# A change to a kernel

A Trainium2 kernel in Tile. Each change is traced through the code before it is run; then its result is given, and at the end why.

## The inputs

From the reference program:

~~~python
D_MODEL = 1024
BATCH = 1
SEQ = 256
DEPTH = 2
EXPAND = 2
WIDTH = EXPAND * D_MODEL
HEAD_DIM = 128
A_HEADS = WIDTH // HEAD_DIM
B_HEADS = WIDTH // HEAD_DIM
N_A = DEPTH // 2
N_B = DEPTH - N_A
CHUNK = 64
Q_BLOCK = 128
EPS = 1e-6
HEAD_DIM_2 = 64
A_HEADS_2 = 8
A_KV_HEADS = 2
A_WIDTH = A_HEADS_2 * HEAD_DIM_2
A_KV_WIDTH = A_KV_HEADS * HEAD_DIM_2
IDX_HEADS = 4
IDX_DIM = 64
IDX_SCALE = (IDX_HEADS * IDX_DIM) ** -0.5
TOPK_MAX = 256
POOL_WINDOWS = (2, 4, 8, 16)
POOL_GROUP = 128
POOL_WIDTH = POOL_GROUP * len(POOL_WINDOWS)
EVEN_MIX_WIDTH = A_WIDTH + POOL_WIDTH
EVEN_IN_COLS = A_WIDTH + 2 * A_KV_WIDTH + IDX_HEADS * IDX_DIM + IDX_DIM + IDX_HEADS + POOL_WIDTH
C_HEADS = 16
C_WIDTH = C_HEADS * HEAD_DIM_2
D_FF = -(-8 * D_MODEL // (3 * 256)) * 256
N_EVEN = (DEPTH + 1) // 2
N_ODD = DEPTH // 2
_drawn_inputs = setup_inputs
def setup_inputs(seed=0):
    out = dict(first_inputs(seed))
    for name, value in second_inputs(seed + 1).items():
        if name != "x":
            out[name + "_2"] = value
    return out
def setup_inputs(seed=0):
    import zlib
    import numpy as np
    out = dict(_drawn_inputs(seed))
    spreads = {}
    factors = {'norm_g': 4.352,
     'a_onorm_g': 6.526,
     'kv_mod_b': 7.15,
     'kv_norm_g': 8.0,
     'kv_fb': 3.01,
     'k_norm_g': 8.0,
     'b_q_norm_g': 8.0,
     'ev_q_norm_g_2': 5.831,
     'ev_k_norm_g_2': 8.0,
     'norm_ffn_g_2': 5.614,
     'ev_pool_scale_2': 5.528}
    for name, (base, spread) in spreads.items():
        noise = np.random.default_rng([zlib.crc32(name.encode()), seed]).standard_normal(out[name].shape)
        drawn = base * np.exp(spread * noise) if base else spread * noise
        out[name] = __import__('jax').numpy.asarray(drawn.astype(out[name].dtype))
    for name, factor in factors.items():
        out[name] = (out[name] * factor).astype(out[name].dtype)
    return out
~~~

## The kernel

This version passes the check below. Parts that the changes do not touch are left out, as marked.

~~~python
from collections import deque
import numpy as np
import concourse.bacc as bacc
import concourse.bass as bass
import concourse.tile as tile
from concourse import mybir
from concourse._compat import with_exitstack
from concourse.bass_utils import run_bass_kernel_spmd
F32 = mybir.dt.float32
F32R = mybir.dt.float32r
U32 = mybir.dt.uint32
AF = mybir.ActivationFunctionType
# ... lines 13 to 15 left out
T, D, W = 256, 1024, 2048
KD = D // 128
# ... lines 18 to 21 left out
EPS = 1e-6
# ... lines 23 to 28 left out
for _n, _w in (
    ("scale0", 8), ("shift0", 8), ("gate0", 8), ("scalekv", 8), ("shiftkv", 8),
    ("scale1", 8), ("shift1", 8), ("gate1", 8),
    ("g0", 8), ("gkv", 8), ("g1", 8), ("lb0", 16), ("lb1", 16), ("onorm", 16),
    ("kg", 1), ("qg", 1), ("mix0", 8), ("mix1", 8), ("ffn0", 8), ("ffn1", 8),
    ("evq", 1), ("evk", 1), ("pscale", 4), ("fb", 1),
):
    VEC[_n] = (sum(w for _, w in VEC.values()), _w)
NVEC = sum(w for _, w in VEC.values())
NADA = 64
# ... lines 39 to 45 stand in the diff
    spl_p = ctx.enter_context(tc.tile_pool(name="spl", bufs=3))
    big = ctx.enter_context(tc.tile_pool(name="big", bufs=1))
    tmp = ctx.enter_context(tc.tile_pool(name="tmp", bufs=1))
# ... lines 49 to 54 stand in the diff
            nc.sync.dma_start(out=t, in_=ap)
    def mark(label):
        mark.next = label
    mark.next = None
    def t2(tag, shape=(128, 512), bufs=None):
        room = {"D": 768, "Q": 544, "X": 768, "Z": 1280}.get(tag, 512)
        t = tmp.tile([128, room], F32, tag=tag, name=tag, bufs=bufs)[:, :int(np.prod(shape[1:]))]
        return t if len(shape) == 2 else t.rearrange("p (a b) -> p a b", a=shape[1])
    def ps(tag, bufs, shape=(128, 512)):
        return psum.tile(list(shape), F32, tag=tag, name="ps_" + tag, bufs=bufs)
    def gps():
        return ps("g", 4)
    def mm(o, l, r, start, stop_):
        i = pe.matmul(o, l, r, start=start, stop=stop_, skip_group_check=True)
        if mark.next:
            MARKS.append((i.ins.name, mark.next))
            mark.next = None
    def mm3(o, wh, wl, ah, al, first, last, weights_move=False):
        for n, (w, v) in enumerate(((wh, ah), (wh, al), (wl, ah))):
            l, r = (v, w) if weights_move else (w, v)
            mm(o, l, r, first and n == 0, last and n == 2)
    def f(x):
        return x.bitcast(F32)
    side = deque()
    def tick():
        for g in list(side):
            try:
                next(g)
            except StopIteration:
                side.remove(g)
# ... lines 85 to 87 left out
    class Stream:
# ... lines 89 to 92 left out
        def add(self, ap, n, ada=None):
            self.items.append((ap, n, ada))
# ... lines 95 to 99 left out
        def load(self, upto):
            while self.loaded <= min(upto, len(self.items) - 1):
                i = self.loaded
                ap, n, _ = self.items[i]
# ... lines 104 to 107 left out
        def do_split(self):
            i = self.split
            _, n, ada = self.items[i]
# ... lines 111 to 116 left out
            else:
# ... lines 118 to 120 left out
                dve.tensor_tensor(l[:, :n], t[:, :n], f(h)[:, :n], ALU.subtract)
# ... lines 122 to 131 left out
    ws = Stream()
    act.preload_act_table_set("natural_log_exp_and_others")
    vec = const.tile([128, NVEC], F32, name="vec")
    nc.sync.dma_start(out=vec, in_=a["vec"])
    xs = const.tile([128, KD, T], F32, name="xs")
    silu_c = tmp.tile([128, 1280], F32, tag="Z", name="silu_c", bufs=1)[:, 0:D]
    nc.scalar.dma_start(out=silu_c, in_=a["c"].to_broadcast([128, D]))
# ... lines 139 to 144 stand in the diff
    ada_acc = const.tile([128, NADA], F32, name="ada_acc")
    k_ada = 0
    for k in range(KD):
# ... lines 148 to 163 stand in the diff
    ws.add(a["wkw"], 544)
    for j in range(1, 6):
        ws.add(a["wev"][j], 2048)
    for j in range(4):
        ws.add(a["wevo"][j], 2048)
    for l in range(2):
# ... lines 170 to 173 left out
                ws.add(a["wodo"][j], 2048)
        for j in range(22):
            ws.add(a["wf"][l, j], 2048)
        for j in range(16):
# ... lines 178 to 183 stand in the diff
    pool.memset(seg, 1.0)
    pool.memset(seg.rearrange("p (c s) -> p c s", s=CHUNK)[:, :, 0:1], 0.0)
    ws.load(1)
    def silu_of(dst, z, e):
        act.activation(e, z, AF.Exp, scale=-1.0)
        act.activation(e, e, AF.Ln, bias=1.0)
        act.activation(e, e, AF.Exp, scale=-1.0)
        dve.tensor_tensor(dst, z, e, ALU.mult)
    ctmp = [t2("A"), t2("B")]
# ... lines 193 to 195 left out
    def rstd_ps(p, r, d, n=512, lnscale=None):
        act.activation(r, p, AF.Ln, bias=eps, scale=1.0 / d)
        if lnscale is None:
            act.activation(r, r, AF.Exp, scale=-0.5)
        else:
            act.activation(r, r, AF.Exp, scale=-0.5, bias=lnscale)
    lb = const.tile([128, NH], F32, name="lb")
    oml = const.tile([128, NH], F32, name="oml")
    lnk = const.tile([128, NH], F32, name="lnk")
    lt = const.tile([128, 3, NH], F32, name="lt")
    dve.tensor_tensor(lt[:, 2], V("lb0", 0, 16), V("lb1", 0, 16), ALU.max)
    dve.tensor_tensor(lt[:, 0], V("lb0", 0, 16), lt[:, 2], ALU.subtract)
    dve.tensor_tensor(lt[:, 1], V("lb1", 0, 16), lt[:, 2], ALU.subtract)
    act.activation(lt[:, 0:2], lt[:, 0:2], AF.Exp)
    dve.tensor_tensor(lt[:, 2], lt[:, 0], lt[:, 1], ALU.add)
    dve.reciprocal(lt[:, 2], lt[:, 2])
# ... lines 212 to 226 stand in the diff
        return h, l
    class Norm:
        def __init__(self, gain=None):
            self.gain = gain
            self.ssq = small.tile([128, T], F32, tag="ssq", name="ssq")
            self.n = 0
            if gain:
                self.h, self.l = new_a()
        def add(self, n):
            v = xs[:, n]
            if self.gain:
                g = V(self.gain, n)
                act.activation(self.h[:, n], v, AF.Identity, scale=g)
                dve.scalar_tensor_tensor(self.l[:, n], v, g, f(self.h)[:, n], ALU.mult, ALU.subtract)
            if self.n == 0:
                act.activation(self.ssq, v, AF.Square)
# ... lines 243 to 259 stand in the diff
        else:
            dve.scalar_tensor_tensor(xs[:, n], acc, gate[:, n:n + 1], xs[:, n], ALU.mult, ALU.add)
    def ada_cols(name, base, n, step):
        t = const.tile([128, n], F32, name="ada_" + name)
        dve.tensor_tensor(t, ada_acc[:, base:base + step * n].rearrange("p (k s) -> p k s", s=step)[:, :, 0], V(name, 0, n), ALU.add)
        return t
    def stream_f(h, l, p, act_h, act_l, ncols=256, k0=0, nk=KD):
        hv = h[:, :nk * ncols].rearrange("p (k n) -> p k n", n=ncols)
        lv = l[:, :nk * ncols].rearrange("p (k n) -> p k n", n=ncols)
        for k in range(nk):
            for n in range(0, ncols, 128):
                m = min(128, ncols - n)
                mm3(p[:m, 2 * n:2 * n + T], hv[:, k, n:n + m], lv[:, k, n:n + m], act_h[:, k], act_l[:, k], k == 0 and n == 0, k == nk - 1)
    def stream_t(h, l, p, act_h, act_l, c0=0, cw=256, ncols=256):
        hv = h[:, :KD * ncols].rearrange("p (k n) -> p k n", n=ncols)
        lv = l[:, :KD * ncols].rearrange("p (k n) -> p k n", n=ncols)
        for k in range(KD):
            for t in range(2):
                s = slice(128 * t, 128 * t + 128)
                mm3(p[:, cw * t:cw * (t + 1)], hv[:, k, c0:c0 + cw], lv[:, k, c0:c0 + cw], act_h[:, k, s], act_l[:, k, s], k == 0 and t == 0, k == KD - 1, weights_move=True)
    def out_proj(nk, oh, ol, done):
# ... lines 281 to 284 left out
        for c in range(nch - tail):
            h, l = ws.take()
            for kk in range(2):
                k = 2 * c + kk
                for n in range(KD):
                    s = slice(1024 * kk + 128 * n, 1024 * kk + 128 * n + 128)
                    mm3(acc[n], h[:, s], l[:, s], oh(k), ol(k), k == 0 and n % 2 == 0, False)
            tick()
        drain()
        last = [ws.take(c) for c in range(tail)]
        for n in (0, 2, 4, 6, 1, 3, 5, 7):
            for c in range(tail):
                for kk in range(2):
                    k = 2 * (nch - tail + c) + kk
                    h, l = last[c]
                    s = slice(1024 * kk + 128 * n, 1024 * kk + 128 * n + 128)
                    mm3(acc[n], h[:, s], l[:, s], oh(k), ol(k), False, k == nk - 1)
            done(n, acc[n])
    def finish_now():
        for n in range(KD):
            nc.sync.dma_start(out=out[:, n], in_=xs[:, n])
    p = ps("m", 1)
# ... lines 307 to 314 stand in the diff
    def modulated(k, r, scl, shf, h, l):
        t = small.tile([128, T], F32, tag="sq", name="hk")
        dve.scalar_tensor_tensor(t, xs[:, k], scl[:, k:k + 1], r, ALU.mult, ALU.mult)
        act.activation(t, t, AF.Identity, bias=shf[:, k:k + 1])
        act.activation(h[:, k], t, AF.Copy)
        dve.tensor_tensor(l[:, k], t, f(h)[:, k], ALU.subtract)
    att_ps = [ps("s", 2), ps("s", 2)]
    att_sb = const.tile([128, 2, 2, 384], F32, name="att_sb")
    pool.memset(att_sb, 0.0)
    for t in att_ps:
        dve.memset(t[64:128, 0:64], 0.0)
# ... lines 326 to 348 stand in the diff
        dve.tensor_tensor(c4(B), c4(A), bl.to_broadcast([128, 8, CHUNK]), ALU.subtract)
        st.update(A=A, B=B, C=Cc, D=Dd)
        return st
    def hgrn_head_b(j, st, pq):
        A, B, Cc, Dd = st["A"], st["B"], st["C"], st["D"]
        act.activation(Cc, Dd, AF.Exp)
        Q, X = t2("Q"), t2("X", (128, 2, 384))
        dve.tensor_tensor(Q, pq, Cc, ALU.mult)
        for h in range(2):
            s = slice(T * h, T * h + T)
            b = lnk[:, 2 * j + h:2 * j + h + 1]
            act.activation(A[:, s], A[:, s], AF.Exp, scale=-1.0, bias=b)
            act.activation(B[:, s], B[:, s], AF.Exp, scale=-1.0, bias=b)
        Qv = Q.rearrange("p (h c s) -> p h c s", h=2, s=CHUNK)
        dl = Cc.rearrange("p (h c s) -> p h c s", h=2, s=CHUNK)[:, :, :, CHUNK - 1:CHUNK]
# ... lines 364 to 368 left out
        st.update(Q=Q, X=X)
    def hgrn_rest(j, st, pv):
        A, B, Q, X = st["A"], st["B"], st["Q"], st["X"]
# ... lines 372 to 398 left out
    def head_norm(j, st, po):
        sq = t2("E")
        act.activation(sq, po, AF.Square)
        yield
        pm = ps("m", 1)
        mm(pm, ones, sq, True, True)
        rr = t2("F")
        rstd_ps(pm, rr, 128.0)
        on = t2("E")
        dve.tensor_tensor(on, po, rr, ALU.mult)
        dve.tensor_tensor(on, on, st["G"], ALU.mult)
        yield
        split_o(oh, ol, 2 * j, on)
    def split_o(h, l, k, v):
        act.copy(h[:, k:k + 2].rearrange("p k t -> p (k t)"), v)
        dve.tensor_tensor(l[:, k:k + 2].rearrange("p k t -> p (k t)"), v, f(h)[:, k:k + 2].rearrange("p k t -> p (k t)"), ALU.subtract)
    def gate_of(j, pg, gain):
        e, g = t2("C"), t2("G", bufs=2)
        act.activation(e, pg, AF.Exp, scale=-1.0)
        act.activation(e, e, AF.Ln, bias=1.0)
        act.activation(e, e, AF.Exp, scale=-1.0)
        if gain:
            for h in range(2):
                s = slice(T * h, T * h + T)
                dve.scalar_tensor_tensor(g[:, s], pg[:, s], V("onorm", 2 * j + h), e[:, s], ALU.mult, ALU.mult)
        else:
            dve.tensor_tensor(g, pg, e, ALU.mult)
# ... lines 426 to 432 stand in the diff
        h, l = ws.take()
        dve.scalar_tensor_tensor(scl0[:, k:k + 1], ada_acc[:, 2 * k:2 * k + 1], 1.0, V("scale0", k), ALU.add, ALU.add)
        dve.tensor_tensor(scl0[:, k:k + 1], scl0[:, k:k + 1], V("g0", k), ALU.mult)
        dve.tensor_tensor(shf0[:, k:k + 1], ada_acc[:, 2 * k + 1:2 * k + 2], V("shift0", k), ALU.add)
        modulated(k, r, scl0, shf0, hh, hl)
        for i, p in enumerate((pfz, pq, pv, pg)):
            for n in range(2):
                if i == 2:
                    s = slice(128 * n, 128 * n + 128)
                    mm3(p[:, 256 * n:256 * n + 256], h[:, 512:768], l[:, 512:768], hh[:, k, s], hl[:, k, s], k == 0 and n == 0, k == KD - 1, weights_move=True)
                else:
                    c = slice(256 * i + 128 * n, 256 * i + 128 * n + 128)
                    mm3(p[:, 256 * n:256 * n + 256], h[:, c], l[:, c], hh[:, k], hl[:, k], k == 0 and n == 0, k == KD - 1)
# ... lines 446 to 449 left out
    st = hgrn_head_a(0, pfz)
# ... lines 451 to 460 left out
    for j in range(1, 8):
        p = gps()
        h, l = ws.take()
        stream_f(h, l, p, hh, hl)
        st = hgrn_head_a(j, p)
        tick()
        p = gps()
        h, l = ws.take()
        stream_f(h, l, p, hh, hl)
        hgrn_head_b(j, st, p)
        tick()
        p = gps()
        h, l = ws.take()
        stream_t(h, l, p, hh, hl)
        rest = hgrn_rest(j, st, p)
        tick()
        p = gps()
        h, l = ws.take()
        stream_f(h, l, p, hh, hl)
        side.append(rest)
        tick()
# ... lines 482 to 496 stand in the diff
        nrm.add(n)
    out_proj(NH, lambda k: oh[:, k], lambda k: ol[:, k], done0)
    dump("oh", f(oh))
    dump("ol", f(ol))
# ... lines 501 to 507 stand in the diff
        modulated(k, r, sckv, shkv, kvh, kvl)
    for k in range(KD):
        modulated(k, r, sc1, sh1, hh, hl)
    wh, wl = ws.take()
    pf = ps("m", 1)
    for k in range(KD):
        s = slice(16 * k, 16 * k + 16)
        mm3(pf[:16, :T], wh[:, s], wl[:, s], kvh[:, k], kvl[:, k], k == 0, k == KD - 1)
    F = t2("F")[:16, 0:T]
    fe = t2("E")[:16].rearrange("p (a t) -> p a t", a=2)
    act.activation(fe[:, 0], pf[:16, :T], AF.Identity, bias=V("fb")[:16])
    act.activation(fe[:, 1], fe[:, 0], AF.Abs)
    act.activation(fe[:, 1], fe[:, 1], AF.Exp, scale=-1.0)
# ... lines 521 to 540 stand in the diff
        dve.tensor_reduce(mx[:, :, 1], sc[:, :, 128:384], AX.X, ALU.max, negate=True)
        for h in range(nheads):
# ... lines 543 to 562 stand in the diff
            pS = ps("s", 2)
# ... lines 564 to 574 stand in the diff
            pt = ps("s", 2)
            transposed(sc, h, pt)
            pts.append(pt)
        pT = att_sb[:, j % 2]
        for h in range(2):
            act.copy(pT[:, h], pts[h][:, 0:384])
        yield
        po = ps("o", 1)
        for h in range(2):
            s = slice(T * h, T * h + T)
            vh = slice(128 * h, 128 * h + 128)
            mm(po[:, s], v[:, 0, vh], pT[:, h, 0:256], True, False)
            mm(po[:, T * h + 128:T * h + T], v[:, 1, vh], pT[:, h, 256:384], False, True)
        on = t2("E")
        dve.tensor_tensor(on, po, st["G"], ALU.mult)
# ... lines 590 to 618 stand in the diff
            for b in range(2):
                pe.transpose(pt[:, 16 * b:16 * b + 16], F[:, 128 * b:128 * b + 128], C("ident")[:16, :16])
            dve.tensor_copy(Ft.rearrange("p b h -> p (b h)"), pt[:, 0:32])
        tick()
        h, l = ws.take()
        p = gps()
        stream_f(h, l, p, hh, hl)
        side.append(fox_queries(j, st, p))
        tick()
        h, l = ws.take()
        p = gps()
        stream_t(h, l, p, kvh, kvl)
        st["v"] = t2("Vv", (128, 2, 256), bufs=2)
        act.copy(st["v"], p.rearrange("p (t c) -> p t c", t=2))
        tick()
# ... lines 634 to 642 stand in the diff
        nrm.add(n)
    out_proj(NH, lambda k: oh[:, k], lambda k: ol[:, k], done1)
    if stop == "l1":
        return finish_now()
    def head_out(k, po):
        act.copy(oh[:, k], po[:, 0:T])
        dve.tensor_tensor(ol[:, k], po[:, 0:T], f(oh)[:, k], ALU.subtract)
    def pv64(po, v, vc, pT, h):
        ro = slice(64 * h, 64 * h + 64)
        mm(po[ro, 0:T], v[:, 0, vc:vc + 64], pT[:, h, 0:256], True, False)
        mm(po[ro, 128:T], v[:, 1, vc:vc + 64], pT[:, h, 256:384], False, True)
    def bc2(x):
        return x[:, None, :].to_broadcast([x.shape[0], 2, T])
    def h2(x):
        return x.rearrange("p (h t) -> p h t", h=2)
    mark("even")
    ah, al = nrm.h, nrm.l
    kz = t2("Z", (128, 1280))[:, 0:1024].rearrange("p (g h t) -> p g h t", g=2, h=2)
    pool.memset(kz[64:128, :, 0], 0.0)
    pool.memset(kz[0:64, :, 1], 0.0)
    poolw = t2("D")
    nc.scalar.dma_start(out=poolw, in_=a["poolw"])
    oh = big.tile([128, NH, T], F32R, name="oh")
    ol = big.tile([128, NH, T], F32R, name="ol")
# ... lines 667 to 676 stand in the diff
    ki = t2("Q", (128, 2, T))
    pool.memset(ki[64:128, 0], 0.0)
    pool.memset(ki[0:64, 1], 0.0)
    wi = small.tile([128, 2, 4], F32, tag="wi", name="wi")
# ... lines 681 to 695 stand in the diff
            pS = ps("s", 2)
            q0 = T * (h // 2)
# ... lines 698 to 704 stand in the diff
                else:
                    dve.scalar_tensor_tensor(score[:, s], work[:, s], w, score[:, s], ALU.mult, ALU.add)
        dve.tensor_tensor(work, score, C("MB"), ALU.add)
        m8 = small.tile([128, 8], F32, tag="m8", name="m8")
        w1, w0 = work[:, 128:384], work[64:128, 0:128]
        for i in range(8):
            dve.max(m8, w1)
            dve.match_replace(w1, m8, w1, TAKEN)
            if i == 3:
                yield
        yield
# ... lines 716 to 718 left out
        yield
        dve.tensor_scalar(sb[:, 128:384], w1, -2.0e38, FAR, ALU.is_gt, ALU.mult)
        pool.memset(sb[0:64, 0:128], 0.0)
        dve.tensor_scalar(sb[64:128, 0:128], w0, -2.0e38, FAR, ALU.is_gt, ALU.mult)
        dve.tensor_tensor(sb, sb, C("MB"), ALU.add)
    sel = select()
# ... lines 725 to 765 stand in the diff
        q = qn[j // 2][:, T * (j % 2):T * (j % 2) + T]
        sc = t2("X", (128, 2, 384))
        for h in range(2):
# ... lines 769 to 776 stand in the diff
        for h in range(2):
            pt = ps("s", 2)
            transposed(sc, h, pt)
            act.copy(pT[:, h], pt[:, 0:384])
        yield
        po = ps("o", 1)
# ... lines 783 to 785 left out
    def dsa_all():
        while sel in side:
            yield
        for j in range(4):
            yield from dsa(j)
    side.append(dsa_all())
    def pooled(i, u):
        pl = t2("B")
# ... lines 794 to 801 left out
            dve.tensor_tensor(c[:, 16:32], e, C("rc")[:, 16 * g:16 * g + 16], ALU.mult)
# ... lines 803 to 805 left out
        for n in range(2):
            g = 2 * i + n
            pm = ps("m", 1)
# ... lines 809 to 814 left out
    for j in range(2):
# ... lines 816 to 821 left out
        tick()
    mark("even_out")
    tick()
    nrm = Norm("ffn0")
    def done_plain(n, acc):
        residual(n, acc)
        nrm.add(n)
# ... lines 829 to 831 left out
    def ffn(nrm, layer):
        ah, al = nrm.h, nrm.l
        oh = big.tile([128, NH, T], F32R, name="oh")
        ol = big.tile([128, NH, T], F32R, name="ol")
        xh, xl = new_a()
        r = None
        def part(j):
            if 2 * j < NH:
# ... lines 840 to 854 stand in the diff
            dve.tensor_tensor(pl, h2(m), f(ph), ALU.subtract)
        for j in range(11):
            h, l = ws.take()
# ... lines 858 to 864 stand in the diff
            stream_f(h, l, p3, ah, al)
            side.append(half(j, p1, p3))
            tick()
        tick()
        for n in range(KD):
            p = gps()
            for i in range(2):
                h, l = ws.take()
                for kk in range(11):
                    k = 11 * i + kk
                    s = slice(128 * kk, 128 * kk + 128)
                    ph, pl = part(k // 2)
                    mm3(p[:, 0:T], h[:, s], l[:, s], ph[:, k % 2], pl[:, k % 2], k == 0, k == KF - 1)
                drain()
            yield n, p[:, 0:T]
    mark("ffn0")
    nxt = Norm("mix1")
    for n, acc in ffn(nrm, 0):
        residual(n, acc)
        nxt.add(n)
    nrm = nxt
# ... lines 886 to 891 stand in the diff
    pool.memset(kz[0:64, :, 1], 0.0)
    oh = big.tile([128, NH, T], F32R, name="oh")
    ol = big.tile([128, NH, T], F32R, name="ol")
    def rev(x):
        return bass.AP(tensor=x.tensor, offset=x.offset + 383, ap=[x.ap[0], [-1, 384]])
    def stick(g, i, q, v):
        X = t2("X", (128, 2, 384))
        Y = t2("D", (128, 2, 384))
        pS = [ps("s", 2) for _ in range(2)]
        for h in range(2):
            mm(pS[h][:, 0:128], q[:, T * i:T * i + 128], kz[:, i, h, 0:128], True, True)
            mm(pS[h][:, 128:384], q[:, T * i + 128:T * i + 256], kz[:, i, h], True, True)
        for h in range(2):
            act.activation(X[:, h], pS[h][:, 0:384], AF.Abs)
        act.activation(X, X, AF.Exp, scale=-1.0)
        act.activation(X, X, AF.Ln, bias=1.0)
        for h in range(2):
            dve.scalar_tensor_tensor(X[:, h], pS[h][:, 0:384], 0.0, X[:, h], ALU.max, ALU.add)
        for h in range(2):
            dve.tensor_tensor_scan(rev(Y[:, h]), rev(C("SM")), rev(X[:, h]), 0.0, ALU.mult, ALU.add)
            dve.tensor_tensor(Y[:, h], pS[h][:, 0:384], Y[:, h], ALU.subtract)
        act.activation(Y, Y, AF.Exp)
        yield
        pT = att_sb[:, i]
        for h in range(2):
            pt = ps("s", 2)
            transposed(Y, h, pt)
            dve.tensor_tensor(pT[:, h], pt[:, 0:384], C("MT"), ALU.mult)
        yield
        po = ps("o", 1)
        for h in range(2):
            pv64(po, v, 128 * i + 64 * h, pT, h)
        head_out(2 * g + i, po)
    for g in range(4):
        h, l = ws.take()
# ... lines 927 to 934 stand in the diff
        h, l = ws.take()
        p = gps()
        stream_f(h, l, p, ah, al)
        for rows, hf in ((lo, 0), (hi, 1)):
            dve.tensor_tensor(kz[rows, :, hf], h2(p)[rows], bc2(r[rows]), ALU.mult)
        tick()
        h, l = ws.take()
        p = gps()
        stream_t(h, l, p, ah, al)
        v = t2("Vv", (128, 2, 256), bufs=2)
        for b in range(2):
            act.activation(v[:, b], p[:, T * b:T * b + T], AF.Identity, scale=rt[:, b:b + 1])
        side.append(stick(g, 0, q, v))
        tick()
        side.append(stick(g, 1, q, v))
    mark("odd_out")
    nrm = Norm("ffn1")
# ... lines 952 to 958 left out
def _constants():
# ... lines 960 to 964 left out
    ident = np.eye(128)
    blk = (p // 64 == np.arange(128)[None, :] // 64) * 1.0
# ... lines 967 to 970 left out
    sm = (key <= query - 2) * 1.0
    mt = (tk < tq) * 1.0
    pos = np.arange(1, 17)
    rc = np.concatenate([1.0 / np.minimum(pos, w) for w in (2, 4, 8, 16)])[None, :] + np.zeros((128, 1))
    return np.ascontiguousarray(np.concatenate([ident, blk, mb, mi, sm, mt, rc], axis=1).astype(np.float32))
def _layout(i):
    A = {}
# ... lines 978 to 984 left out
    parts = dict(
        shift0=cols(mb[0][:D]), scale0=cols(mb[0][D:2 * D]), gate0=cols(mb[0][2 * D:]),
        shiftkv=cols(kvb[:D]), scalekv=cols(kvb[D:]),
        shift1=cols(mb[1][:D]), scale1=cols(mb[1][D:2 * D]), gate1=cols(mb[1][2 * D:]),
        g0=cols(ng[0]), gkv=cols(i["kv_norm_g"]), g1=cols(ng[1]),
        lb0=cols(i["a_lb_logits"][0]), lb1=cols(i["a_lb_logits"][1]), onorm=cols(i["a_onorm_g"][0]),
        kg=cols(i["k_norm_g"]), qg=cols(i["b_q_norm_g"][0]),
        mix0=cols(i["norm_mix_g_2"][0]), mix1=cols(i["norm_mix_g_2"][1]),
        ffn0=cols(i["norm_ffn_g_2"][0]), ffn1=cols(i["norm_ffn_g_2"][1]),
        evq=cols(np.tile(i["ev_q_norm_g_2"][0], 2)), evk=cols(np.tile(i["ev_k_norm_g_2"][0], 2)),
# ... lines 995 to 1013 left out
    def rows(w):
# ... lines 1015 to 1048 left out
~~~

## The check

Each version is built for the chip and then run in the instruction-level simulator with its race detector on. The run must end, and the outputs must be finite and agree with the reference within bounds. A version can fail by a data race, a semaphore race, a deadlock, NaN or inf, wrong values, a read of memory that it has not written, or a refusal by the build. The simulator fills memory that was never written with NaN and refuses most reads of bytes that still belong to an earlier tile. Tile gives a tile its slot at its first write; tiles of one tag take their slots in the order in which the code first writes them, while other ready work may be reordered; a deadlock over slots is found when the kernel is built.

## Change 1, to the kernel above

~~~diff
--- before.py
+++ after.py
@@ -39,7 +39,6 @@
 @with_exitstack
 def hybrid_kernel(ctx, tc, a, out, stop=None):
     nc = tc.nc
-    ctx.enter_context(tc.manual_schedule())
     pe, dve, act, pool = nc.tensor, nc.vector, nc.scalar, nc.gpsimd
     const = ctx.enter_context(tc.tile_pool(name="const", bufs=1))
     raw_p = ctx.enter_context(tc.tile_pool(name="raw", bufs=4))
@@ -49,6 +48,7 @@
     small = ctx.enter_context(tc.tile_pool(name="small", bufs=2))
     dram = ctx.enter_context(tc.tile_pool(name="dram", bufs=1, space=bass.MemoryType.DRAM))
     psum = ctx.enter_context(tc.tile_pool(name="ps", bufs=1, space=PSUM))
+    BLK = ((0, slice(0, 128), 128), (1, slice(128, 384), 256))
     def dump(name, ap):
         if DBG:
             t = nc.dram_tensor("dbg_" + name, ap.shape, F32, kind="ExternalOutput").ap()
@@ -139,6 +139,7 @@
     nc.sync.dma_start(out=xs, in_=a["x"])
     CW = a["cst"].shape[1]
     cst = const.tile([128, CW], F32, name="cst")
+    nc.scalar.dma_start(out=cst, in_=a["cst"])
     def V(name, i=0, n=1):
         o, w = VEC[name]
         return vec[:, o + i:o + i + n]
@@ -148,16 +149,23 @@
         ws.add(a["ada"][k], 2048, ada=2 * k)
         ws.add(a["wa0"][k], 1024)
     k_ada = 8
+    def add_ada():
+        nonlocal k_ada
+        ws.add(a["ada"][k_ada], 2048, ada=2 * k_ada)
+        k_ada += 1
     for j in range(28):
         ws.add(a["wa"][j], 2048)
-        if j >= 2 and k_ada < 32:
-            ws.add(a["ada"][k_ada], 2048, ada=2 * k_ada)
-            k_ada += 1
+        if j >= 2 and j % 2 == 0 and k_ada < 21:
+            add_ada()
     for j in range(8):
         ws.add(a["wao"][j], 2048)
+        if k_ada < 28:
+            add_ada()
     ws.add(a["wfl"], 128)
     for j in range(32):
         ws.add(a["wb"][j], 2048)
+        if j >= 8 and k_ada < 32:
+            add_ada()
     for j in range(8):
         ws.add(a["wbo"][j], 2048)
     ws.add(a["wev"][0], 2048)
@@ -178,6 +186,8 @@
             ws.add(a["wf2"][l, j], 1408)
     ones = const.tile([128, 128], F32, name="ones")
     eps = const.tile([128, 1], F32, name="eps")
+    mhalf = const.tile([128, 16], F32, name="mhalf")
+    pool.memset(mhalf, -0.5)
     seg = const.tile([128, 512], F32, name="seg")
     pool.memset(ones, 1.0)
     pool.memset(eps, EPS)
@@ -212,15 +222,27 @@
     dve.tensor_tensor(lb, lt[:, 0], lt[:, 2], ALU.mult)
     dve.tensor_scalar(oml, lb, -1.0, 1.0, ALU.mult, ALU.add)
     act.activation(lnk, oml, AF.Ln)
-    def sumsq_ps(src):
+    def C(name):
+        o = {"ident": 0, "blk": 128, "MB": 256, "MI": 640, "SM": 1024, "MT": 1408, "rc": 1792}[name]
+        w = {"ident": 128, "blk": 128, "MB": 384, "MI": 384, "SM": 384, "MT": 384, "rc": 64}[name]
+        return cst[:, o:o + w]
+    def rsqrt_small(m, n):
+        pool.tensor_tensor(m, m, mhalf[:, :n], ALU.pow)
+    def stream_r(p, both=True):
+        rt = small.tile([128, 2], F32, tag="rt", name="rt")
+        dve.tensor_scalar(rt, p[:, 0:2], 1.0 / D, EPS, ALU.mult, ALU.add)
+        rsqrt_small(rt, 2)
+        dg = small.tile([128, T], F32, tag="sq", name="dg")
+        for b in range(2):
+            dve.tensor_scalar(dg[:, 128 * b:128 * b + 128], C("ident"), rt[:, b:b + 1], None, ALU.mult)
         p = ps("m", 1)
-        for k, s in enumerate(src):
-            mm(p[:, :T], ones, s, k == 0, k == len(src) - 1)
-        return p
-    def new_r(p):
+        mm(p[:, :T], ones, dg, True, True)
         r = small.tile([128, T], F32, tag="r", name="r")
-        rstd_ps(p[:, :T], r, float(D))
-        return r
+        dve.tensor_copy(r, p[:, :T])
+        return r, rt
+    def token_sums(p, src, first, last):
+        for b in range(2):
+            mm(p[:, b:b + 1], src[:, 128 * b:128 * b + 128], ones[:, 0:1], first and b == 0, last)
     def new_a():
         h = big.tile([128, KD, T], F32R, tag="ah", name="ah", bufs=2)
         l = big.tile([128, KD, T], F32R, tag="al", name="al", bufs=2)
@@ -243,17 +265,15 @@
             else:
                 q = small.tile([128, T], F32, tag="sq", name="sq")
                 act.activation(q, v, AF.Square)
-                dve.tensor_tensor(self.ssq, self.ssq, q, ALU.add)
+                if self.n < KD - 1:
+                    dve.tensor_tensor(self.ssq, self.ssq, q, ALU.add)
+                self.last = q
             self.n += 1
         def r(self):
-            return new_r(sumsq_ps([self.ssq]))
-        def r_tok(self):
             p = ps("m", 1)
-            for i in range(2):
-                mm(p[:, i:i + 1], self.ssq[:, 128 * i:128 * i + 128], ones[:, 0:1], True, True)
-            r = small.tile([128, 2], F32, tag="rt", name="rt")
-            rstd_ps(p[:, 0:2], r, float(D))
-            return r
+            token_sums(p, self.ssq, True, False)
+            token_sums(p, self.last, False, True)
+            return stream_r(p)
     def residual(n, acc, gate=None):
         if gate is None:
             dve.tensor_tensor(xs[:, n], acc, xs[:, n], ALU.add)
@@ -307,8 +327,8 @@
     for k in range(KD):
         q = small.tile([128, T], F32, tag="sq", name="sq")
         act.activation(q, xs[:, k], AF.Square)
-        mm(p[:, :T], ones, q, k == 0, k == KD - 1)
-    r = new_r(p)
+        token_sums(p, q, k == 0, k == KD - 1)
+    r, _ = stream_r(p)
     hh, hl = new_a()
     scl0 = const.tile([128, KD], F32, name="scl0")
     shf0 = const.tile([128, KD], F32, name="shf0")
@@ -326,23 +346,20 @@
         dve.memset(t[64:128, 256:320], 0.0)
     oh = big.tile([128, NH, T], F32R, name="oh")
     ol = big.tile([128, NH, T], F32R, name="ol")
-    def C(name):
-        o = {"ident": 0, "blk": 128, "MB": 256, "MI": 640, "SM": 1024, "MT": 1408, "rc": 1792}[name]
-        w = {"ident": 128, "blk": 128, "MB": 384, "MI": 384, "SM": 384, "MT": 384, "rc": 64}[name]
-        return cst[:, o:o + w]
     def c4(x):
         return x.rearrange("p (c s) -> p c s", s=CHUNK)
     def hgrn_head_a(j, pfz):
         st = {}
         A, B, Cc, Dd = t2("A"), t2("B"), t2("C"), t2("D")
-        dve.tensor_scalar(A, pfz, -80.0, None, ALU.max)
-        act.activation(B, A, AF.Exp, scale=-1.0)
+        act.activation(B, pfz, AF.Abs)
+        act.activation(B, B, AF.Exp, scale=-1.0)
         act.activation(B, B, AF.Ln, bias=1.0)
-        act.activation(Cc, B, AF.Exp, scale=-1.0)
+        dve.scalar_tensor_tensor(A, pfz, 0.0, B, ALU.max, ALU.add)
+        dve.scalar_tensor_tensor(B, pfz, 0.0, B, ALU.min, ALU.subtract)
+        act.activation(Cc, B, AF.Exp)
         for h in range(2):
             s = slice(T * h, T * h + T)
             act.activation(Cc[:, s], Cc[:, s], AF.Ln, scale=oml[:, 2 * j + h:2 * j + h + 1], bias=lb[:, 2 * j + h:2 * j + h + 1])
-        dve.tensor_tensor(A, A, B, ALU.add)
         dve.tensor_tensor_scan(Dd, seg, Cc, 0.0, ALU.mult, ALU.add)
         dve.tensor_tensor(A, A, Dd, ALU.add)
         bl = c4(Dd)[:, :, CHUNK - 1:CHUNK]
@@ -426,7 +443,6 @@
         return g
     mark("hgrn")
     ws.ensure(3)
-    nc.scalar.dma_start(out=cst[:, :CW], in_=a["cst"])
     pfz, pq, pv, pg = gps(), gps(), gps(), gps()
     dump("r", r)
     for k in range(KD):
@@ -482,15 +498,6 @@
         st["G"] = gate_of(j, p, True)
     mark("hgrn_out")
     gate0 = ada_cols("gate0", 16, 8, 1)
-    shkv = ada_cols("shiftkv", 25, 8, 2)
-    sckv = ada_cols("scalekv", 24, 8, 2)
-    dve.tensor_scalar(sckv, sckv, 1.0, None, ALU.add)
-    dve.tensor_tensor(sckv, sckv, V("gkv", 0, 8), ALU.mult)
-    sh1 = ada_cols("shift1", 41, 8, 2)
-    sc1 = ada_cols("scale1", 40, 8, 2)
-    dve.tensor_scalar(sc1, sc1, 1.0, None, ALU.add)
-    dve.tensor_tensor(sc1, sc1, V("g1", 0, 8), ALU.mult)
-    gate1 = ada_cols("gate1", 56, 8, 1)
     nrm = Norm()
     def done0(n, acc):
         residual(n, acc, gate0)
@@ -501,7 +508,15 @@
     if stop == "l0":
         return finish_now()
     mark("fox")
-    r = nrm.r()
+    shkv = ada_cols("shiftkv", 25, 8, 2)
+    sckv = ada_cols("scalekv", 24, 8, 2)
+    dve.tensor_scalar(sckv, sckv, 1.0, None, ALU.add)
+    dve.tensor_tensor(sckv, sckv, V("gkv", 0, 8), ALU.mult)
+    sh1 = ada_cols("shift1", 41, 8, 2)
+    sc1 = ada_cols("scale1", 40, 8, 2)
+    dve.tensor_scalar(sc1, sc1, 1.0, None, ALU.add)
+    dve.tensor_tensor(sc1, sc1, V("g1", 0, 8), ALU.mult)
+    r, _ = nrm.r()
     kvh, kvl = new_a()
     hh, hl = new_a()
     for k in range(KD):
@@ -521,20 +536,14 @@
     act.activation(fe[:, 1], fe[:, 1], AF.Ln, bias=1.0)
     dve.scalar_tensor_tensor(fe[:, 1], fe[:, 0], 0.0, fe[:, 1], ALU.min, ALU.subtract)
     one16 = ones[:16, 0:1].to_broadcast([16, T])
+    dve.tensor_scalar(fe[:, 1], fe[:, 1], -1.0, None, ALU.mult)
     dve.tensor_tensor_scan(F, one16, fe[:, 1], 0.0, ALU.mult, ALU.add)
     Fd = dram.tile([16, T], F32, name="Fd")
     nc.scalar.dma_start(out=Fd, in_=F)
     Ft = const.tile([128, 2, 16], F32, name="Ft")
-    kscale = float(128.0 ** -0.5)
-    lnks = const.tile([128, 1], F32, name="lnks")
-    pool.memset(lnks, float(np.log(kscale)))
-    def fox_norm(p, sq, gain, dst, lnscale=None):
-        pm = ps("m", 1)
-        mm(pm, ones, sq, True, True)
-        rr = t2("F")
-        rstd_ps(pm, rr, 128.0, lnscale=lnscale)
-        dve.scalar_tensor_tensor(dst, p, V(gain), rr, ALU.mult, ALU.mult)
-    def softmax(sc, heads, bias_of, nheads=2):
+    qkg = const.tile([128, 1], F32, name="qkg")
+    dve.tensor_tensor(qkg, V("qg"), V("kg"), ALU.mult)
+    def softmax(sc, nheads=2):
         mx = small.tile([128, nheads, 2], F32, tag="mx", name="mx")
         sm = small.tile([128, nheads, 2], F32, tag="sm", name="sm")
         dve.tensor_reduce(mx[:, :, 0], sc[:, :, 0:128], AX.X, ALU.max, negate=True)
@@ -543,20 +552,20 @@
             for b, s in ((0, slice(0, 128)), (1, slice(128, 384))):
                 act.activation(sc[:, h, s], sc[:, h, s], AF.Exp, bias=mx[:, h, b:b + 1], accum_out=sm[:, h, b:b + 1])
         return sm
-    def normalize(sc, sm, nheads=2):
+    def normalize(sc, sm, nheads=2, by=1.0):
         dve.reciprocal(sm, sm)
         for h in range(nheads):
             for b, s in ((0, slice(0, 128)), (1, slice(128, 384))):
-                dve.tensor_scalar(sc[:, h, s], sc[:, h, s], sm[:, h, b:b + 1], None, ALU.mult)
+                dve.tensor_scalar(sc[:, h, s], sc[:, h, s], sm[:, h, b:b + 1], by, ALU.mult, ALU.mult)
     def transposed(sc, h, pt):
         for i in range(3):
             pe.transpose(pt[:, 128 * i:128 * i + 128], sc[:, h, 128 * i:128 * i + 128], C("ident"))
     def fox_rest(j, st):
-        kn, qn, v, Fb = st["kn"], st["qn"], st["v"], st["Fb"]
-        NF = st["NF"]
-        for h in range(2):
-            pool.tensor_tensor(NF[:, h, 0:128], C("MB")[:, 0:128], Fb[:, h, 0:128], ALU.subtract)
-            pool.tensor_tensor(NF[:, h, 128:384], C("MB")[:, 128:384], Fb[:, h], ALU.subtract)
+        kn, qn, v, rq, NF, Fb = (st[x] for x in ("kn", "qn", "v", "rq", "NF", "Fb"))
+        for h in range(2):
+            for b, s, w in BLK:
+                dve.scalar_tensor_tensor(
+                    NF[:, h, s], Fb[:, h, 0:w], Ft[:, b, 2 * j + h:2 * j + h + 1], C("MB")[:, s], ALU.subtract, ALU.add)
         yield
         sc = t2("X", (128, 2, 384))
         for h in range(2):
@@ -564,11 +573,11 @@
             q0 = T * h
             mm(pS[:, 0:128], qn[:, q0:q0 + 128], kn[:, q0:q0 + 128], True, True)
             mm(pS[:, 128:384], qn[:, q0 + 128:q0 + 256], kn[:, q0:q0 + 256], True, True)
-            for b, s in ((0, slice(0, 128)), (1, slice(128, 384))):
-                dve.scalar_tensor_tensor(sc[:, h, s], pS[:, s], Ft[:, b, 2 * j + h:2 * j + h + 1], NF[:, h, s], ALU.add, ALU.add)
-        yield
-        sm = softmax(sc, None, None)
-        normalize(sc, sm)
+            for b, s, _ in BLK:
+                dve.scalar_tensor_tensor(sc[:, h, s], pS[:, s], rq[:, 2 * h + b:2 * h + b + 1], NF[:, h, s], ALU.mult, ALU.add)
+        yield
+        sm = softmax(sc)
+        normalize(sc, sm, by=0.5)
         yield
         pts = []
         for h in range(2):
@@ -590,29 +599,54 @@
         yield
         split_o(oh, ol, 2 * j, on)
     def fox_keys(j, st, p):
-        sq = t2("A")
-        act.activation(sq, p, AF.Square)
-        yield
+        sq, ss = t2("A"), small.tile([128, 4], F32, tag="ssk", name="ssk")
+        for i in range(4):
+            s = slice(128 * i, 128 * i + 128)
+            act.activation(sq[:, s], p[:, s], AF.Square, accum_out=ss[:, i:i + 1])
+        dve.tensor_scalar(ss, ss, 1.0 / 128, EPS, ALU.mult, ALU.add)
+        rsqrt_small(ss, 4)
+        yield
+        kt = t2("F")
+        for i in range(4):
+            s = slice(128 * i, 128 * i + 128)
+            dve.tensor_scalar(kt[:, s], p[:, s], ss[:, i:i + 1], None, ALU.mult)
+        yield
+        pt = ps("s", 2)
+        for b in range(2):
+            for h in range(2):
+                pe.transpose(pt[:, T * h + 128 * b:T * h + 128 * b + 128], kt[:, T * b + 128 * h:T * b + 128 * h + 128], C("ident"))
         st["kn"] = t2("D")
-        fox_norm(p, sq, "kg", st["kn"])
+        act.activation(st["kn"], pt, AF.Identity, scale=qkg)
     def fox_queries(j, st, p):
         sq = t2("B")
         act.activation(sq, p, AF.Square)
-        yield
         st["qn"] = t2("Q")
+        act.copy(st["qn"], p)
+        yield
         z = t2("Z", (128, 1280))
         st["NF"], st["Fb"] = z[:, 0:768].rearrange("p (h t) -> p h t", h=2), z[:, 768:1280].rearrange("p (h t) -> p h t", h=2)
         nc.scalar.dma_start(out=st["Fb"], in_=Fd[2 * j:2 * j + 2, :].rearrange("h t -> (h t)")[None, :].to_broadcast([128, 512]).rearrange("p (h t) -> p h t", h=2))
-        fox_norm(p, sq, "qg", st["qn"], lnscale=lnks)
+        pm = ps("m", 1)
+        for i in range(4):
+            mm(pm[:, i:i + 1], sq[:, 128 * i:128 * i + 128], ones[:, 0:1], True, True)
+        rq = small.tile([128, 4], F32, tag="rq", name="rq")
+        dve.tensor_scalar(rq, pm[:, 0:4], 128.0 * EPS, None, ALU.add)
+        rsqrt_small(rq, 4)
+        st["rq"] = rq
         yield
         yield from fox_rest(j, st)
+    def tanh_gate(pg):
+        e, g = t2("C"), t2("G", bufs=2)
+        act.activation(e, pg, AF.Tanh, scale=0.5)
+        dve.scalar_tensor_tensor(g, e, 1.0, pg, ALU.add, ALU.mult)
+        return g
     oh = big.tile([128, NH, T], F32R, name="oh")
     ol = big.tile([128, NH, T], F32R, name="ol")
     for j in range(8):
         st = {}
         h, l = ws.take()
         p = gps()
-        stream_f(h, l, p, kvh, kvl)
+        stream_t(h, l, p, kvh, kvl)
         side.append(fox_keys(j, st, p))
         if j == 0:
             pt = ps("o", 1)
@@ -634,9 +668,10 @@
         h, l = ws.take()
         p = gps()
         stream_f(h, l, p, hh, hl)
-        st["G"] = gate_of(j, p, False)
+        st["G"] = tanh_gate(p)
         tick()
     mark("fox_out")
+    gate1 = ada_cols("gate1", 56, 8, 1)
     nrm = Norm("mix0")
     def done1(n, acc):
         residual(n, acc, gate1)
@@ -667,10 +702,11 @@
     h, l = ws.take()
     p = gps()
     stream_f(h, l, p, ah, al)
-    r = nrm.r()
-    rt = nrm.r_tok()
+    r, rt = nrm.r()
+    rt2 = small.tile([128, 2], F32, tag="rt2", name="rt2")
+    dve.tensor_tensor(rt2, rt, rt, ALU.mult)
     qi = t2("A")
-    dve.tensor_tensor(h2(qi), h2(p), bc2(r), ALU.mult)
+    act.copy(qi, p)
     h, l = ws.take()
     p = gps()
     stream_f(h, l, p, ah, al, ncols=68)
@@ -681,15 +717,15 @@
     wr = small.tile([128, T], F32, tag="sq", name="wr")
     dve.tensor_tensor(ki[0:64, 0], p[0:64, 0:T], r[0:64], ALU.mult)
     dve.tensor_tensor(ki[64:128, 1], p[0:64, 0:T], r[0:64], ALU.mult)
-    dve.tensor_tensor(wr[64:68], p[64:68, 0:T], r[64:68], ALU.mult)
+    dve.tensor_copy(wr[64:68], p[64:68, 0:T])
     sb = t2("C")[:, 0:384]
-    BL = ((0, slice(0, 128)), (1, slice(128, 384)))
     def select():
         yield
         pt = ps("m", 1)
         for b in range(2):
             pe.transpose(pt[:, 4 * b:4 * b + 4], wr[64:68, 128 * b:128 * b + 128], C("ident")[64:68, 64:68])
-        dve.tensor_scalar(wi.rearrange("p b h -> p (b h)"), pt[:, 0:8], float(256 ** -0.5), None, ALU.mult)
+        for b in range(2):
+            dve.tensor_scalar(wi[:, b], pt[:, 4 * b:4 * b + 4], rt2[:, b:b + 1], float(256 ** -0.5), ALU.mult, ALU.mult)
         X = t2("X", (128, 2, 384))
         score, work = X[:, 0], X[:, 1]
         for h in range(4):
@@ -698,7 +734,7 @@
             mm(pS[:, 0:128], qi[:, q0:q0 + 128], ki[:, h % 2, 0:128], True, True)
             mm(pS[:, 128:384], qi[:, q0 + 128:q0 + 256], ki[:, h % 2], True, True)
             act.activation(work, pS[:, 0:384], AF.Relu)
-            for b, s in BL:
+            for b, s, _ in BLK:
                 w = wi[:, b, h:h + 1]
                 if h == 0:
                     dve.tensor_scalar(score[:, s], work[:, s], w, None, ALU.mult)
@@ -725,41 +761,61 @@
     side.append(sel)
     tick()
     h, l = ws.take()
-    pk, pv = gps(), gps()
-    hv, lv = (x.rearrange("p (k n) -> p k n", n=256) for x in (h, l))
-    for k in range(KD):
-        mm3(pk[:, 0:T], hv[:, k, 0:128], lv[:, k, 0:128], ah[:, k], al[:, k], k == 0, k == KD - 1)
-    stream_t(h, l, pv, ah, al, c0=128, cw=128)
+    pkv = gps()
+    stream_t(h, l, pkv, ah, al)
     v = t2("Vv", (128, 2, 256), bufs=2)
     for b in range(2):
-        act.activation(v[:, b, 0:128], pv[:, 128 * b:128 * b + 128], AF.Identity, scale=rt[:, b:b + 1])
-    def ev_norm(dst_of, n, p, gain, lnscale=None):
-        x, sq = t2("E"), t2("B")
-        if n == 1:
-            dve.tensor_tensor(x[:, :T], p[:, :T], r, ALU.mult)
-        else:
-            dve.tensor_tensor(h2(x), h2(p), bc2(r), ALU.mult)
-        act.activation(sq[:, :n * T], x[:, :n * T], AF.Square)
+        act.activation(v[:, b, 0:128], pkv[:, T * b + 128:T * b + T], AF.Identity, scale=rt[:, b:b + 1])
+    lo, hi = slice(0, 64), slice(64, 128)
+    evg = const.tile([128, 1], F32, name="evg")
+    dve.tensor_tensor(evg, V("evq"), V("evk"), ALU.mult)
+    def ev_keys():
+        sq, ss = t2("B"), small.tile([128, 4], F32, tag="ssk", name="ssk")
+        for b in range(2):
+            for g in range(2):
+                s = slice(T * b + 64 * g, T * b + 64 * g + 64)
+                act.activation(sq[:, s], pkv[:, s], AF.Square, scale=rt[:, b:b + 1], accum_out=ss[:, 2 * b + g:2 * b + g + 1])
+        dve.tensor_scalar(ss, ss, 1.0 / 64, EPS, ALU.mult, ALU.add)
+        rsqrt_small(ss, 4)
+        kt = t2("F")
+        for b in range(2):
+            dve.tensor_scalar(ss[:, 2 * b:2 * b + 2], ss[:, 2 * b:2 * b + 2], rt[:, b:b + 1], None, ALU.mult)
+            for g in range(2):
+                s = slice(T * b + 64 * g, T * b + 64 * g + 64)
+                dve.tensor_scalar(kt[:, 128 * b + 64 * g:128 * b + 64 * g + 64], pkv[:, s], ss[:, 2 * b + g:2 * b + g + 1], None, ALU.mult)
+        yield
+        pt = ps("s", 2)
+        for b in range(2):
+            pe.transpose(pt[:, 128 * b:128 * b + 128], kt[:, 128 * b:128 * b + 128], C("ident"))
+        for g, rows in ((0, lo), (1, hi)):
+            for hf, out_rows in ((0, lo), (1, hi)):
+                dve.tensor_scalar(kz[out_rows, g, hf], pt[rows, 0:T], evg[rows], None, ALU.mult)
+    side.append(ev_keys())
+    tick()
+    qn, rqs = [], []
+    def ev_queries(p, q, rq):
+        sq = t2("B")
+        act.activation(sq, p, AF.Square)
+        act.copy(q, p)
         yield
         pm = ps("m", 1)
-        mm(pm[:, :n * T], C("blk"), sq[:, :n * T], True, True)
-        rr = t2("F")
-        rstd_ps(pm[:, :n * T], rr[:, :n * T], 64.0, lnscale=lnscale)
-        for dst, rows in dst_of:
-            dve.scalar_tensor_tensor(dst, x[rows, :n * T], V(gain)[rows], rr[rows, :n * T], ALU.mult, ALU.mult)
-    lo, hi, al_ = slice(0, 64), slice(64, 128), slice(0, 128)
-    side.append(ev_norm([(kz[lo, 0, 0], lo), (kz[hi, 0, 1], lo), (kz[lo, 1, 0], hi), (kz[hi, 1, 1], hi)], 1, pk, "evk"))
-    tick()
-    lneighth = const.tile([128, 1], F32, name="lneighth")
-    pool.memset(lneighth, float(np.log(0.125)))
-    qn = []
+        for b in range(2):
+            for i in range(2):
+                o = 4 * b + 2 * i
+                mm(pm[:, o:o + 2], sq[:, T * i + 128 * b:T * i + 128 * b + 128], C("blk")[:, 0:128:64], True, True)
+        for b in range(2):
+            dve.tensor_scalar(rq[:, b], pm[:, 4 * b:4 * b + 4], rt2[:, b:b + 1], 64.0 * EPS, ALU.mult, ALU.add)
+        rsqrt_small(rq.rearrange("p b h -> p (b h)"), 8)
+        for b in range(2):
+            dve.tensor_scalar(rq[:, b], rq[:, b], rt[:, b:b + 1], None, ALU.mult)
     for j in range(2):
         h, l = ws.take()
         p = gps()
         stream_f(h, l, p, ah, al)
-        q = t2("G", bufs=2)
+        q, rq = t2("G", bufs=2), small.tile([128, 2, 4], F32, tag="rqe", name="rqe")
         qn.append(q)
-        side.append(ev_norm([(q, al_)], 2, p, "evq", lnscale=lneighth))
+        rqs.append(rq)
+        side.append(ev_queries(p, q, rq))
         tick()
     def dsa(j):
         g = j // 2
@@ -769,8 +825,10 @@
             pS = ps("s", 2)
             mm(pS[:, 0:128], q[:, 0:128], kz[:, g, h, 0:128], True, True)
             mm(pS[:, 128:384], q[:, 128:256], kz[:, g, h], True, True)
-            dve.tensor_tensor(sc[:, h], pS[:, 0:384], sb, ALU.add)
-        sm = softmax(sc, None, None)
+            for b, s, _ in BLK:
+                w = rqs[j // 2][:, b, 2 * (j % 2) + h:2 * (j % 2) + h + 1]
+                dve.scalar_tensor_tensor(sc[:, h, s], pS[:, s], w, sb[:, s], ALU.mult, ALU.add)
+        sm = softmax(sc)
         normalize(sc, sm)
         yield
         pT = att_sb[:, j % 2]
@@ -840,15 +898,12 @@
                 return oh[:, 2 * j:2 * j + 2], ol[:, 2 * j:2 * j + 2]
             return xh[:, 2 * j - NH:2 * j - NH + 2], xl[:, 2 * j - NH:2 * j - NH + 2]
         def half(j, p1, p3):
-            u, e = t2("A"), t2("B")
+            u = t2("A")
             dve.tensor_tensor(h2(u), h2(p1), bc2(r), ALU.mult)
-            act.activation(e, u, AF.Exp, scale=-1.0)
-            act.activation(e, e, AF.Ln, bias=1.0)
-            act.activation(e, e, AF.Exp, scale=-1.0)
+            act.activation(u, u, AF.Silu)
             yield
             m = t2("C")
             dve.tensor_tensor(h2(m), h2(p3), bc2(r), ALU.mult)
-            dve.tensor_tensor(u, u, e, ALU.mult)
             dve.tensor_tensor(m, m, u, ALU.mult)
             ph, pl = part(j)
             act.copy(ph, h2(m))
@@ -858,7 +913,7 @@
             p1 = gps()
             stream_f(h, l, p1, ah, al)
             if j == 0:
-                r = nrm.r()
+                r, _ = nrm.r()
             tick()
             h, l = ws.take()
             p3 = gps()
@@ -886,6 +941,7 @@
     if stop == "f0":
         return finish_now()
     mark("odd")
+    tc.keep_in_program_order(act.preload_act_table_set("natural_log_exp_and_others"))
     ah, al = nrm.h, nrm.l
     kz = t2("Z", (128, 1280))[:, 0:1024].rearrange("p (g h t) -> p g h t", g=2, h=2)
     pool.memset(kz[64:128, :, 0], 0.0)
@@ -927,8 +983,7 @@
         p = gps()
         stream_f(h, l, p, ah, al)
         if g == 0:
-            r = nrm.r()
-            rt = nrm.r_tok()
+            r, rt = nrm.r()
         q = t2("G", bufs=2)
         dve.scalar_tensor_tensor(h2(q), h2(p), 0.125, bc2(r), ALU.mult, ALU.mult)
         tick()
~~~

### Trace

1. Hunks in order.
- `tc.manual_schedule()` is removed; `BLK` is added.
- The `cst` DMA and `C()` move up.
- `add_ada` spreads the `ada` items over the `wa`, `wao` and `wb` loops.
- New const tile `mhalf`; `rsqrt_small` (GpSimd `pow`), `stream_r` and `token_sums` use PSUM tag "m" and small tags "rt", "sq", "r".
- `Norm.add` keeps `self.last` (tag "sq"); `Norm.r` returns `(r, rt)`.
- `hgrn_head_a` reads `pfz` three times, without the clamp.
- The `shkv` to `sc1` reads move after `out_proj`; `gate1` moves after the fox loop.
- `F` is negated; `fox_keys`, `fox_queries` and `fox_rest` are rewritten (tags F, D, Q, "s", "m", "ssk", "rq"); `tanh_gate` and `by=0.5` are added.
- Even layer: `rt2`, unscaled `qi` and `wr`, one `pkv`, `ev_keys`, `ev_queries` ("rqe").
- The ffn uses `AF.Silu`; a table preload comes right after `mark("odd")`.

2. Are the `ada_acc` columns written before they are read? Item k carries `ada=2*k`. The `wa` loop adds at j = 2, 4, ..., 26, which is 13 items, k = 8..20. The `wao` loop adds k = 21..27 after j = 0..6. The `wb` loop adds k = 28..31 after j = 8..11.
- `gate0` reads columns 16..23 (k = 8..11), placed after `wa[8]` at the latest.
- `sckv` and `shkv` read 24..39 (k = 12..19). `sc1` and `sh1` read 40..55 (k = 20..27). Item 27 precedes `wao[7]`, which `out_proj` takes before these reads.
- `gate1` reads 56..63 (k = 28..31), after all 32 `wb` takes.

The stream order covers every read. The body of `take` is left out.

3. Does `token_sums` accumulate correctly in one bank? Only `first and b == 0` starts. The Trainium skill, "PSUM — Partial Sum Buffer", says a start clears the bits of the whole bank, and that a matmul without it overwrites where the bit is clear. At k = 0, column 0 starts and column 1 overwrites; trips 1..7 add. In `Norm.r`, `ssq` holds chunks 0..6 (`if self.n < KD - 1`) and `self.last` adds chunk 7. The sum covers eight chunks.

4. Slots in `stream_r`. Tag "m" has one slot. The first `p` is last read by `dve.tensor_scalar(rt, p[:, 0:2], ...)`, which needs nothing from the second `p`. Tag "sq" has two slots: `self.last` holds one and `dg` takes the other. In the fox part, `modulated` asks for "sq" only after `nrm.r()`, whose matmuls are the last readers of `last`. In the even layer `wr` follows `nrm.r()`. `ones.T @ dg` puts `rt[token]` in column token on every partition, which is the old `r`. No cycle forms.

5. Engines. `rsqrt_small` runs on GpSimd with `rt`, `ss`, `rq` and `mhalf`, all in SBUF, with n = 2, 4, 8 ≤ 16. `mhalf` is set before the first `stream_r`. On whether `ALU.pow` is legal on GpSimd the Trainium skill does not say. The new VectorE instructions take at most one PSUM tensor each. `pt[rows]` and `evg[rows]` start on the same partition. `C("blk")[:, 0:128:64]` steps along the free dimension and gives two columns.

6. `hgrn_head_a`. With L = ln(1+exp(-|z|)), `A = max(z,0)+L` is softplus(z), the old `A+B`. `B = min(z,0)-L` is log sigmoid(z), so `Cc` is sigmoid(z). For very negative z, `Ln` still receives `lb` as bias, a positive softmax weight. The values match.

7. Fox bias. The old score was s + Ft[q] + MB − Fb[k]. With F' = −F, `NF = (Fb' − Ft') + MB` equals Ft − Fb + MB. `rq = (Σq² + 128·EPS)^-0.5` equals rstd·128^-0.5. Column i of `pm` covers `sq[:, 128i:128i+128]`, so i = 2h+b, the index read. These are single matmuls, so repeated starts lose no data. `(tanh(z/2)+1)·z` is 2·silu(z), cancelled by `by=0.5`. `kt[:, T*b+128*h]` lands at `pt[:, T*h+128*b]`, as `kn[:, q0:q0+256]` expects.

8. Who writes `Ft` before `fox_rest` reads it? The `if j == 0` block writes it from `F = t2("F")[:16, 0:T]` through `pe.transpose`, before the first `tick()`. `kt = t2("F")` is written only after the first `yield` of `fox_keys`, so the readers of `F` come earlier in the code.

9. Is `st["kn"]` there in time? `fox_keys` now has two yields. Within trip j, tick 1 (after keys) runs part 1. Tick 2 runs keys part 2, then queries part 1. Tick 3 runs keys part 3, which sets `kn`, then queries part 2, which sets `rq`. Tick 4 enters `fox_rest`, which finds `kn`, `qn`, `v`, `rq`, `NF` and `Fb` set.

10. Overlap with trip j−1. Its `fox_rest` writes `NF` at tick 4 of j−1. Then in trip j it runs scores at tick 1, softmax at tick 2, transposes and PV with `st["G"]` from tick 3, and `split_o` by the next ticks.
- `qn`, `kn` and `NF` of j−1 are last read at tick 1. The new Q is written at tick 2, the new D and Z at tick 3.
- Tag "s": the older generator takes two `pts`; the printed `act.copy(pT...)` comes before the yield, so the `pt` of the keys waits only on earlier code.
- Tag "g", four slots: the keys' `p` is last read at tick 2, ahead of the `gps()` call four later.
- G and Vv keep two slots, with timing unchanged.

Between trips j−1 and j, no tile waits on a later reader.

11. Even layer, `select`. The old score was Σ relu(r·q·k)·(r·w). The new one is relu(q·k)·w·rt², equal because rt > 0. The partitions of `wi[:, b]` are the query tokens of block b. Rounding may move a near tie in the top-k, which the printed lines cannot settle. Tag "rt" has two slots, and `rt` is the only live tile there.

12. `ev_keys`. `pkv[:, T*b + c]` holds keys at c = 0..127 and values at 128..255, matching `T*b+128:T*b+T`. The transposed `pt[:, 0:256]` is fully written, with group g on rows 64g. All four `kz` quarters are written at the second tick. `evg` is tiled twice, so either half is right. `sq` is never read after its partial writes.

13. `ev_queries`. Column o = 4b+2i+h matches `rq[:, b, 2*(j%2)+h]`. (rt²Σq² + 64·EPS)^-0.5 · rt equals rstd·0.125·rt. Ticks after `side.append(sel)`: the first runs `sel` to its opening yield, the second to `i == 3`, the third and fourth pass the next two yields. At least one printed yield remains. `rqs[0]` is written at the fourth tick and `rqs[1]` at the fifth. `dsa_all` waits `while sel in side`, and `ev_queries` precedes it in the deque. "rqe" has two slots for two tiles. Tag B passes from `ev_queries(1)` to `pooled`; lines 816 to 821 are left out, and the old `sq` had the same lifetime across its one yield.

14. ffn. `Silu` in place on `u` gives the old `u·e`. Tag A is read in part 2 before the next `half` writes it. The Trainium skill, "ScalarE: Activation LUTs", warns that a function missing from the active set gives wrong results, and says that the compiler back end places a load where one is needed. `Tanh` and `Silu` rest on such a load being placed.

15. Removed schedule and space. No manual semaphore appears in the printed code, so no wait goes with `manual_schedule`; Tile derives them. New SBUF per partition: `mhalf` 64 B, `qkg` and `evg`, plus "rt2", "ssk", "rq" and "rqe" at two small slots each, under 1 KiB. The total cannot be formed. PSUM tags remain 4+1+2+1 = 8 banks.

16. Weighing. No traced place yields a certain fault. Open risks are a slot deadlock under reordering, refusal of GpSimd `pow`, and top-k ties. The riskiest new access is the read of `ada_acc` columns 54..55 by `sc1` and `sh1`, closed by `if k_ada < 28: add_ada()` placing item 27 before `wao[7]`. The forecast is a pass.

Verdict before the run: it passes the check (chance of passing: 62 in 100).

### Result

The version passed the check.

## Why change 1 passed

A near version read memory that it had not written, or went out of bounds:

~~~text
RuntimeError: Attempt to read data for sbuf tensor ada_acc_87 (id: 10) accessed memory that's partially uninitialized
~~~

From that version to this one:

~~~diff
--- before.py
+++ after.py
@@ -499,12 +499,4 @@
     mark("hgrn_out")
     gate0 = ada_cols("gate0", 16, 8, 1)
-    shkv = ada_cols("shiftkv", 25, 8, 2)
-    sckv = ada_cols("scalekv", 24, 8, 2)
-    dve.tensor_scalar(sckv, sckv, 1.0, None, ALU.add)
-    dve.tensor_tensor(sckv, sckv, V("gkv", 0, 8), ALU.mult)
-    sh1 = ada_cols("shift1", 41, 8, 2)
-    sc1 = ada_cols("scale1", 40, 8, 2)
-    dve.tensor_scalar(sc1, sc1, 1.0, None, ALU.add)
-    dve.tensor_tensor(sc1, sc1, V("g1", 0, 8), ALU.mult)
     nrm = Norm()
     def done0(n, acc):
@@ -517,4 +509,12 @@
         return finish_now()
     mark("fox")
+    shkv = ada_cols("shiftkv", 25, 8, 2)
+    sckv = ada_cols("scalekv", 24, 8, 2)
+    dve.tensor_scalar(sckv, sckv, 1.0, None, ALU.add)
+    dve.tensor_tensor(sckv, sckv, V("gkv", 0, 8), ALU.mult)
+    sh1 = ada_cols("shift1", 41, 8, 2)
+    sc1 = ada_cols("scale1", 40, 8, 2)
+    dve.tensor_scalar(sc1, sc1, 1.0, None, ALU.add)
+    dve.tensor_tensor(sc1, sc1, V("g1", 0, 8), ALU.mult)
     r, _ = nrm.r()
     kvh, kvl = new_a()
~~~

The change rests on a rule that comes from the code: a read of `ada_acc` must be written after the `ws.take()` calls that bring in the items filling those columns. A read placed earlier can find no writer to wait for; how far the stream works ahead of a take is left out.

The kernel before the change added an item after every `wa[j]` from j = 2, so items 8..31 were in by j = 25. That protected the reads at `mark("hgrn_out")`. Now `j % 2 == 0 and k_ada < 21` puts only items 8..20 there. Items 21..27 follow `wao[0]` to `wao[6]`, which `out_proj` takes.

With `ada=2 * k_ada` and two columns per item (the writing lines are left out), items 21..27 own columns 42..55. `sh1` reads 41, 43, ..., 55 and `sc1` reads 40, 42, ..., 54.

The near version kept these reads before `out_proj` and stopped with "sbuf tensor ada_acc_87 ... partially uninitialized". The message names no column; the reader is likely `sh1`, the first in the code to reach past item 20. This version puts the block after `mark("fox")`, behind `wao[7]`. `shkv` and `sckv` need only items 12..19.

On a chip the early read would likely take stale SBUF bytes (not run). The simulator pass settles nothing about the chip.

The trace in hindsight. The forecast was right. Step 2 decided it, and its item and column counts recount correctly; it rested on the left-out `take` and split bodies. Step 16 credited `if k_ada < 28`, which only places item 27; the moved reads close the risk.

Step 13 is false at "At least one printed yield remains": `select` prints four yields and four ticks reach all four, so `sel` ends at the fifth tick unless left-out lines hold another. `ev_queries` still runs before `dsa_all`. Its tag B claim leaned on left-out lines, and step 14 assumed the table loads get placed.

The result settles, for build and simulator only: no slot deadlock, GpSimd `pow` accepted, enough space, top-k differences within bounds.

To carry over. When a change moves items later in a weight stream whose takes fill a shared accumulator such as `ada_acc`, map each column range that is read to its item number. Then check that the read stands after the take that brings in the last such item.
